# A change to a kernel

A Trainium2 kernel in Tile. Each change is traced through the code before it is run; then its result is given, and at the end why.

## The inputs

From the reference program:

~~~python
D_MODEL = 1024
BATCH = 1
SEQ = 512
DEPTH = 1
DEC_BATCH = 8
DEC_SEQ = 1
PAST_LEN = 4096
PAGE_SIZE = 128
FOX_HEADS = 8
FOX_HD = 64
FOX_W = FOX_HEADS * FOX_HD
GLA_HEADS = 4
GLA_DK = 64
GLA_DV = 128
GLA_K_W = GLA_HEADS * GLA_DK
GLA_V_W = GLA_HEADS * GLA_DV
GLA_RANK = 16
GLA_GATE_NORM = 16.0
GLA_CHUNK = 64
Q_BLOCK = 128
D_FF = 4 * D_MODEL
EPS = 1e-6
D_IN = 3 * FOX_W + FOX_HEADS + 2 * GLA_K_W + 2 * GLA_V_W + GLA_RANK + 2 * D_MODEL
kernel_name = 'fox_gla_gated_hybrid_step'
F32 = jnp.float32
_drawn_inputs = setup_inputs
def setup_inputs(seed: int = 0) -> dict:
    key = jax.random.key(seed)
    ks = jax.random.split(key, 24)
    n_pages = PAST_LEN // PAGE_SIZE
    n_used = DEC_BATCH * n_pages
    n_pool = n_used + max(1, n_used // 4)
    def nrm(k, shape, s):
        return jax.random.normal(k, shape, F32) * s
    def gain(k, n):
        return 1.0 + nrm(k, (DEPTH, n), 0.05)
    page_table = jax.random.permutation(ks[0], n_pool)[:n_used].reshape(DEC_BATCH, n_pages).astype(jnp.int32)
    return {
        'x_prompt': nrm(ks[1], (BATCH, SEQ, D_MODEL), 1.0),
        'x_sample': nrm(ks[2], (DEC_BATCH, DEC_SEQ, D_MODEL), 1.0),
        'cache_k': nrm(ks[3], (DEPTH, n_pool, PAGE_SIZE, FOX_HEADS, FOX_HD), 1.0),
        'cache_v': nrm(ks[4], (DEPTH, n_pool, PAGE_SIZE, FOX_HEADS, FOX_HD), 1.0),
        'cache_logf': jax.nn.log_sigmoid(nrm(ks[5], (DEPTH, n_pool, PAGE_SIZE, FOX_HEADS), 1.0) + 4.0),
        'state_gla': nrm(ks[6], (DEPTH, DEC_BATCH, GLA_HEADS, GLA_DK, GLA_DV), 0.3),
        'page_table': page_table,
        'g_pre_mix': gain(ks[7], D_MODEL),
        'w_in': nrm(ks[8], (DEPTH, D_MODEL, D_IN), D_MODEL ** -0.5),
        'b_f': jax.random.uniform(ks[9], (DEPTH, FOX_HEADS), F32, 2.0, 6.0),
        'w_alpha_up': nrm(ks[10], (DEPTH, GLA_RANK, GLA_K_W), GLA_RANK ** -0.5),
        'b_alpha': nrm(ks[11], (DEPTH, GLA_K_W), 0.1),
        'g_gla_norm': gain(ks[12], GLA_DV),
        'w_fox_out': nrm(ks[13], (DEPTH, FOX_W, D_MODEL), FOX_W ** -0.5),
        'w_gla_out': nrm(ks[14], (DEPTH, GLA_V_W, D_MODEL), GLA_V_W ** -0.5),
        'w_o': nrm(ks[15], (DEPTH, D_MODEL, D_MODEL), D_MODEL ** -0.5),
        'g_post_mix': gain(ks[16], D_MODEL),
        'g_pre_mlp': gain(ks[17], D_MODEL),
        'w_up': nrm(ks[18], (DEPTH, D_MODEL, D_FF), D_MODEL ** -0.5),
        'w_down': nrm(ks[19], (DEPTH, D_FF, D_MODEL), D_FF ** -0.5),
        'g_post_mlp': gain(ks[20], D_MODEL),
    }
def setup_inputs(seed=0):
    import zlib
    import numpy as np
    out = dict(_drawn_inputs(seed))
    spreads = {}
    factors = {}
    for name, (base, spread) in spreads.items():
        noise = np.random.default_rng([zlib.crc32(name.encode()), seed]).standard_normal(out[name].shape)
        drawn = base * np.exp(spread * noise) if base else spread * noise
        out[name] = __import__('jax').numpy.asarray(drawn.astype(out[name].dtype))
    for name, factor in factors.items():
        out[name] = (out[name] * factor).astype(out[name].dtype)
    return out
~~~

## The kernel

This version passes the check below. Parts that the changes do not touch are left out, as marked.

~~~python
from contextlib import ExitStack
import numpy as np
import concourse.bass as bass
import concourse.bass_isa as bass_isa
import concourse.tile as tile
from concourse import mybir
from concourse.masks import make_identity
F32 = mybir.dt.float32
F32R = mybir.dt.float32r
BF16 = mybir.dt.bfloat16
I32 = mybir.dt.int32
AF = mybir.ActivationFunctionType
ALU = mybir.AluOpType
AX = mybir.AxisListType
PSUM = bass.MemoryType.PSUM
RED = bass_isa.ReduceOp
D = 1024
T = 512
NB = 8
H = 8
GH = 4
FF = 4096
EPS = 1e-6
TS = T + NB
FP, LP = 2, 3
PA, PB, PC, PD, PE_ = 0.5, 1, 2, 2, 1.5
LK, LV = 1, 0
TO = 1
DPRI = 0
BU = dict(h=4, c8=9, wh=8, wl=8, raw=4, kk=2, kv=3, td=2, ts=4, qb=2, tj=1)
PK = 2
MERGED = 2
MS = 2
KJ = 2
NG = 32 // KJ
# ... lines 36 to 38 left out
C_Q, C_K, C_V, C_FL, C_QG, C_KG, C_VG, C_OG, C_LR, C_GF, C_GG = (
    0, 512, 1024, 1536, 1544, 1800, 2056, 2568, 3080, 3096, 4120)
def emit(tc, I, O):
    with ExitStack() as ctx:
        _emit(ctx, tc, I, O, MERGED)
def _emit(ctx, tc, I, O, merged):
    nc = tc.nc
    V, S, G, PE = nc.vector, nc.scalar, nc.gpsimd, nc.tensor
    const = ctx.enter_context(tc.tile_pool(name="const", bufs=1))
    sb = ctx.enter_context(tc.tile_pool(name="sb", bufs=1))
    pp = ctx.enter_context(tc.tile_pool(name="pp", bufs=1, space=PSUM))
    BUFS = BU
    PBUFS = dict(mm=3, x=3, d=1, dv=1)
    n_ = [0]
    def new(shape, tag, dt=F32, bufs=None):
        n_[0] += 1
        return sb.tile(shape, dt, tag=tag, name=f"{tag}_{n_[0]}", bufs=bufs or BUFS[tag])
    def c8(dt=F32, shape=None):
        return new(shape or [128, 4, 512], "c8", dt)
    def ps(tag):
        n_[0] += 1
        return pp.tile([128, 512], F32, tag=tag, name=f"p{tag}_{n_[0]}", bufs=PBUFS[tag])
    def cst(shape, name, dt=F32):
        return const.tile(shape, dt, tag=name, name=name)
    def small(shape, name, bufs=2, dt=F32):
        n_[0] += 1
        return sb.tile(shape, dt, tag=name, name=f"{name}_{n_[0]}", bufs=bufs)
    def mm(out, lhsT, rhs, start, stop):
        PE.matmul(out=out, lhsT=lhsT, rhs=rhs, start=start, stop=stop)
    ptab = cst([32, 8], "ptab", I32)
    nc.sync.dma_start(out=ptab, in_=I["page_table"].rearrange("b n -> n b"))
    xsamp = c8(shape=[8, 1024])
    nc.sync.dma_start(out=xsamp, in_=I["x_sample"].rearrange("b l d -> (b l) d"))
    xv = I["x_prompt"].rearrange("o (t p) d -> (o p) t d", p=128)
    xts = []
    for i in range(2):
        x = c8(shape=[128, 2, 1024])
        nc.sync.dma_start(out=x, in_=xv[:, 2 * i:2 * i + 2, :])
        xts.append(x)
    vecs = new([20, 128], "td")
    r0 = 0
    VEC = {}
    for nm, n in (("g_pre_mix", 8), ("g_pre_mlp", 8), ("b_alpha", 2), ("g_gla_norm", 1)):
        nc.sync.dma_start(out=vecs[r0:r0 + n, :], in_=I[nm].rearrange("o (k p) -> (o k) p", p=128))
        VEC[nm] = r0
        r0 += n
    bfc = cst([8, 1], "bfc")
    nc.sync.dma_start(out=bfc, in_=I["b_f"].rearrange("o h -> h o"))
    wau = cst([48, 256], "wau")
    nc.sync.dma_start(out=wau[32:48, :], in_=I["w_alpha_up"][0])
    ident = cst([128, 128], "ident")
    make_identity(nc, ident)
    idb = cst([128, 128], "idb", BF16)
    V.tensor_copy(out=idb, in_=ident)
    selp = new([32, 32, 4], "td")
    G.memset(selp, 0.0)
    G.affine_select(out=selp, in_=selp, pattern=[[-1, 32], [0, 4]], compare_op=ALU.not_equal, fill=1.0,
                    base=0, channel_multiplier=1)
    ip = cst([128, 1], "ip", I32)
    G.iota(ip, pattern=[[0, 1]], base=0, channel_multiplier=1)
    maskb = cst([128, 128], "maskb", BF16)
    G.memset(maskb, 0.0)
    G.affine_select(out=maskb, in_=maskb, pattern=[[-1, 128]], compare_op=ALU.is_ge, fill=-1e30,
                    base=0, channel_multiplier=1)
    sel = cst([128, 32], "sel")
    G.memset(sel, 0.0)
    for g in range(4):
        G.affine_select(out=sel[:, 0:8], in_=sel[:, 0:8], pattern=[[-1, 8]], compare_op=ALU.not_equal, fill=1.0,
                        base=-32 * g, channel_multiplier=1)
    tri = cst([128, 128], "tri")
    G.memset(tri, 1.0)
    G.affine_select(out=tri, in_=tri, pattern=[[-1, 128]], compare_op=ALU.is_ge, fill=0.0,
                    base=0, channel_multiplier=1)
    ones = cst([128, 1], "ones")
    V.memset(ones, 1.0)
    mhalf = cst([128, 4], "mhalf")
    V.memset(mhalf, -0.5)
    oh8 = ident[0:8, 0:8]
    it = cst([128, 32], "it", I32)
    G.iota(it, pattern=[[1, 32]], base=0, channel_multiplier=0)
    ip31 = cst([128, 1], "ip31", I32)
    V.tensor_scalar(out=ip31, in0=ip, scalar1=31, scalar2=None, op0=ALU.bitwise_and)
    xr = new([128, 32], "ts", I32)
    V.tensor_tensor(out=xr, in0=it, in1=ip31.to_broadcast([128, 32]), op=ALU.bitwise_xor)
    lmask = {}
    for lg in (4, 3, 2, 1, 0):
        a = cst([128, 32], f"lm{lg}", I32)
        b = new([128, 32], "td", I32)
        V.tensor_scalar(out=a, in0=xr, scalar1=lg, scalar2=None, op0=ALU.logical_shift_right)
        V.tensor_scalar(out=a, in0=a, scalar1=1, scalar2=None, op0=ALU.is_equal)
        V.tensor_scalar(out=b, in0=it, scalar1=lg, scalar2=1, op0=ALU.logical_shift_right, op1=ALU.bitwise_and)
        V.tensor_tensor(out=a, in0=a, in1=b, op=ALU.bitwise_and)
        lmask[lg] = a
    lmf = cst([128, 32], "lmf")
    V.tensor_copy(out=lmf, in_=lmask[4])
    ptf = cst([32, 8], "ptf")
    V.tensor_copy(out=ptf, in_=ptab)
    pi = ps("d")
    mm(pi[:, :8], selp.rearrange("a b c -> a (b c)"), ptf, True, True)
    ip3 = cst([128, 1], "ip3", I32)
    V.tensor_scalar(out=ip3, in0=ip, scalar1=3, scalar2=None, op0=ALU.bitwise_and)
    ip3f = cst([128, 1], "ip3f")
    V.tensor_copy(out=ip3f, in_=ip3)
    ixl = cst([128, 8], "ixl")
    V.tensor_scalar(out=ixl, in0=pi[:, :8], scalar1=4.0, scalar2=ip3f[:, 0:1], op0=ALU.mult, op1=ALU.add)
    ixli = cst([128, 8], "ixli", I32)
    V.tensor_copy(out=ixli, in_=ixl)
    i8f = cst([128, NG], "i8f")
    V.tensor_copy(out=i8f, in_=it[:, 0:NG])
    ixk = new([128, 8, NG], "td")
    V.scalar_tensor_tensor(out=ixk, in0=ixl[:, :, None].to_broadcast([128, 8, NG]), scalar=float(NG),
                           in1=i8f[:, None, :].to_broadcast([128, 8, NG]), op0=ALU.mult, op1=ALU.add)
    ixki = cst([128, 8, NG], "ixki", I32)
    V.tensor_copy(out=ixki, in_=ixk)
    lfv = I["cache_logf"].rearrange("l n (r j) h -> (l n r) (j h)", j=32)
    kvw = I["cache_k"].rearrange("l n (r j) h d -> (l n r) (j h d)", j=KJ)
    vvw = I["cache_v"].rearrange("l n (r j) h d -> (l n r) (j h d)", j=KJ)
    def logf_load(b):
        t = small([128, 32, 8], "lf8", 1)
        G.indirect_dma_start(out=t.rearrange("p k h -> p (k h)"), out_offset=None, in_=lfv,
                             in_offset=bass.IndirectOffsetOnAxis(ap=ixli[:, b:b + 1], axis=0))
        return t
    def page_load(view, b, g, tag):
        t = new([128, KJ * 512], tag)
        G.indirect_dma_start(out=t, out_offset=None, in_=view,
                             in_offset=bass.IndirectOffsetOnAxis(ap=ixki[:, b, g:g + 1], axis=0))
        return t
    vt = ps("d")
    PE.transpose(out=vt[:, :20], in_=vecs[:20, :], identity=ident[:20, :20]) if r0 == 20 else \
        PE.transpose(out=vt[:, :r0], in_=vecs[:r0, :], identity=ident[:r0, :r0])
    vcol = cst([128, 20], "vcol")
    V.tensor_copy(out=vcol[:, :r0], in_=vt[:, :r0])
    V.tensor_scalar(out=vcol[:, VEC["g_gla_norm"]:VEC["g_gla_norm"] + 1], in0=vcol[:, VEC["g_gla_norm"]:VEC["g_gla_norm"] + 1],
                    scalar1=0.5, scalar2=None, op0=ALU.mult)
    gpm, gpl, bal, ggl = (vcol[:, VEC[k]:VEC[k] + n] for k, n in
                          (("g_pre_mix", 8), ("g_pre_mlp", 8), ("b_alpha", 2), ("g_gla_norm", 1)))
    def rsqrt(ss, P, n, scale):
        a, r = (small([128, 16], f"rs{i}", 2)[:P, :n] for i in range(2))
        V.tensor_scalar(out=a, in0=ss, scalar1=scale, scalar2=EPS, op0=ALU.mult, op1=ALU.add)
        G.tensor_tensor(out=r, in0=a, in1=mhalf[:P, :n], op=ALU.pow)
        return r
    def split(raw, hi, lo):
        S.copy(out=hi, in_=raw)
        V.tensor_tensor(out=lo, in0=raw, in1=hi.bitcast(F32), op=ALU.subtract)
    def wview(name, r_0=0, r_1=None):
        w = I[name][0]
        w = w[r_0:r_1 or w.shape[0], :]
        return w.rearrange("(k p) n -> p k n", p=128)
    def wload(view, c0, tag="raw", pk=PK):
        raws = []
        for k in range(0, view.shape[1], pk):
            raw = new([128, pk, 256], tag)
            nc.sync.dma_start(out=raw, in_=view[:, k:k + pk, c0:c0 + 256])
            raws.append(raw)
        return raws
    def wsplit(raws):
        w = []
        for raw in raws:
            hi, lo = new(list(raw.shape), "wh", F32R), new(list(raw.shape), "wl", F32R)
            split(raw, hi, lo)
            w.append((hi, lo))
        return w
    plan, ready = [], []
    def want(view, c0, early=None):
        plan.append((view, c0, early))
    def prepare():
        view, c0, early = plan.pop(0)
        raws = wload(view, c0)
        x = early(raws) if early else None
        ready.append((wsplit(raws), x, raws))
    def take():
        while len(ready) < 2 and plan:
            prepare()
        return ready.pop(0)
    def dense_fm(out, w, m, xh, xl, nk, M=128):
        c = slice(m * 128, m * 128 + M)
        kp = nk // len(w)
        for k in range(nk):
            hi, lo = w[k // kp]
            mm(out, hi[:, k % kp, c], xh(k), k == 0, False)
            mm(out, hi[:, k % kp, c], xl(k), False, False)
            mm(out, lo[:, k % kp, c], xh(k), False, k == nk - 1)
    def dense_fm2(w, m, xh, xl, nk, M=128):
# ... lines 222 to 224 left out
        for r in (slice(0, 256), slice(256, TS)):
            p = ps("mm")
            o = p[:M, 0:r.stop - r.start]
            for k in range(nk):
# ... lines 229 to 231 left out
                mm(o, lo[:, k % kp, c], xh(k)[:, r], False, k == nk - 1)
            out.append(p)
        return out
    def dense_tok(out, w, t, xh, xl, nk):
        kp = nk // len(w)
        c = slice(t * 128, t * 128 + 128)
        for k in range(nk):
            hi, lo = w[k // kp]
            mm(out, xh(k)[:, c], hi[:, k % kp, :], k == 0, False)
            mm(out, xh(k)[:, c], lo[:, k % kp, :], False, False)
            mm(out, xl(k)[:, c], hi[:, k % kp, :], False, k == nk - 1)
    def sproj_ps(lhs, raws, tag="d"):
        p = ps(tag)
        pk = raws[0].shape[1]
        nk = pk * len(raws)
        for k in range(nk):
            g = slice(32 * (k % 4), 32 * (k % 4) + 32)
            mm(p[g, 0:256], lhs[:, k, :], raws[k // pk][:, k % pk, :], k < 4, k >= nk - 4)
        return p
    def sproj(lhs, raws, tag="d"):
        p = sproj_ps(lhs, raws, tag)
        e = new([128, 256], "td")
        S.copy(out=e, in_=p[:, 0:256])
        return e, p
    def gsum_fm(e, c0, n, out):
        mm(out, e[:, c0:c0 + n], sel[:, 0:8], True, True)
    def gsum_tok(e, out):
        mm(out, sel[:, 0:8], e, True, True)
    def norm_T(x, rs, gcol, th, tl, t, tag="d"):
        for i in range(2):
            h = new([128, 512], "td")
            S.activation(out=h, in_=x[:, i * 512:(i + 1) * 512], func=AF.Copy, scale=rs)
            p = ps(tag)
            for j in range(4):
                PE.transpose(out=p[:, j * 128:(j + 1) * 128], in_=h[:, j * 128:(j + 1) * 128], identity=ident)
            r = new([128, 4, 128], "td")
            V.tensor_tensor(out=r, in0=p.rearrange("p (j t) -> p j t", j=4),
                            in1=gcol[:, 4 * i:4 * i + 4, None].to_broadcast([128, 4, 128]), op=ALU.mult)
            c = slice(t * 128, t * 128 + 128)
            split(r, th[i][:, :, c], tl[i][:, :, c])
    def norm_T_sample(x, rs, gcol, out):
        p = ps("d")
        for i in range(2):
            h = new([8, 512], "td")
            V.tensor_scalar(out=h, in0=x[i][0:8, :], scalar1=rs, scalar2=None, op0=ALU.mult)
            for j in range(4):
                k = 4 * i + j
                PE.transpose(out=p[:, k * 8:k * 8 + 8], in_=h[:, j * 128:(j + 1) * 128], identity=ident[:8, :8])
        V.tensor_tensor(out=out[:, :, 0:8], in0=p[:, :64].rearrange("p (k b) -> p k b", b=8),
                        in1=gcol[:, :, None].to_broadcast([128, 8, 8]), op=ALU.mult)
    def sumsq(x, acc):
        j = new(list(x.shape), "tj", BF16)
        S.activation(out=j, in_=x, func=AF.Square, accum_out=acc)
    def htiles():
        return [[new([128, 4, TS], "h", F32R) for _ in range(2)] for _ in range(2)]
    hsT = cst([128, 8, 32], "hsT")
    G.memset(hsT, 0.0)
    hh, hl = htiles()
    sss = small([8, 1], "sss")
    sumsq(xsamp, sss)
    norm_T_sample([xsamp[:, 0:512], xsamp[:, 512:1024]], rsqrt(sss, 8, 1, 1.0 / D), gpm, hsT)
    for i in range(2):
        split(hsT[:, 4 * i:4 * i + 4, 0:8], hh[i][:, :, T:TS], hl[i][:, :, T:TS])
    xh = lambda k: hh[k // 4][:, k % 4, :]
    xl = lambda k: hl[k // 4][:, k % 4, :]
    def x_norm(t):
        x = xts[t // 2][:, t % 2, :]
        ssx = small([128, 1], "ssx")
        sumsq(x, ssx)
        norm_T(x, rsqrt(ssx, 128, 1, 1.0 / D), gpm, hh, hl, t)
    win = wview("w_in")
    def poly_logsig(dst, x, y, acc):
        V.scalar_tensor_tensor(out=y, in0=x, scalar=-1.0, in1=x, op0=ALU.mult, op1=ALU.max)
        S.activation(out=y, in_=y, func=AF.Exp, scale=-1.0)
        V.tensor_scalar(out=acc, in0=y, scalar1=LOG1P[9], scalar2=None, op0=ALU.mult)
        for k in range(8, -1, -1):
            V.scalar_tensor_tensor(out=acc, in0=acc, scalar=LOG1P[k], in1=y, op0=ALU.add, op1=ALU.mult)
        V.scalar_tensor_tensor(out=dst, in0=x, scalar=0.0, in1=acc, op0=ALU.min, op1=ALU.subtract)
    zraw = new([128, 8, 64], "ts")
    V.memset(zraw, 0.0)
    nc.sync.dma_start(out=zraw[:, :, 0:8], in_=win[:, :, C_FL:C_FL + 8])
    nc.sync.dma_start(out=zraw[:, :, 32:48], in_=win[:, :, C_LR:C_LR + 16])
    lr = cst([48, TS], "lr")
    lfs = cst([8, 8], "lfs")
    def gates_small():
        zhi, zlo = new([128, 8, 64], "ts", F32R), new([128, 8, 64], "ts", F32R)
        split(zraw, zhi, zlo)
        zw = [(zhi, zlo)]
        pz = dense_fm2(zw, 0, xh, xl, 8, M=64)
        S.copy(out=lr[32:48, 0:256], in_=pz[0][32:48, 0:256])
        S.copy(out=lr[32:48, 256:TS], in_=pz[1][32:48, 0:264])
        flx, fls = new([8, 512], "td"), small([8, 8], "lf", 3)
        S.activation(out=flx[:, 0:256], in_=pz[0][0:8, 0:256], func=AF.Identity, bias=bfc[:, 0:1])
        S.activation(out=flx[:, 256:512], in_=pz[1][0:8, 0:256], func=AF.Identity, bias=bfc[:, 0:1])
        S.activation(out=fls, in_=pz[1][0:8, 256:264], func=AF.Identity, bias=bfc[:, 0:1])
        p = ps("d")
        PE.transpose(out=p[0:8, 0:8], in_=fls, identity=ident[:8, :8])
        lfx, lfy, lfa = (small([8, 8], "lf", 3) for i in range(3))
        V.tensor_copy(out=lfx, in_=p[0:8, 0:8])
        poly_logsig(lfs, lfx, lfy, lfa)
        nc.sync.dma_start(out=O["logf_sample"].rearrange("o b l h -> (o b l) h"), in_=lfs)
        plf = ps("d")
        for t in range(4):
            PE.transpose(out=plf[:, t * 8:t * 8 + 8], in_=flx[:, t * 128:(t + 1) * 128], identity=ident[:8, :8])
        lft = cst([128, 4, 8], "lft")
        l3 = [small([128, 32], "lf3", 3) for _ in range(3)]
        V.tensor_copy(out=l3[0], in_=plf[:, 0:32])
        poly_logsig(lft.rearrange("p t h -> p (t h)"), *l3)
        nc.sync.dma_start(out=O["logf_prompt"].rearrange("o q (t p) h -> (o q p) t h", p=128), in_=lft)
        plb = ps("d")
        for t in range(4):
            PE.transpose(out=plb[0:8, t * 128:(t + 1) * 128], in_=lft[:, t, :], identity=ident)
        F1, nF1 = new([8, 512], "td"), new([8, 512], "td")
        V.tensor_tensor_scan(out=F1, data0=ones[0:8, 0:1].to_broadcast([8, 512]), data1=plb[0:8, :], initial=0.0,
                             op0=ALU.mult, op1=ALU.add)
        V.tensor_scalar(out=nF1, in0=F1, scalar1=-1.0, scalar2=None, op0=ALU.mult)
        for n in range(2):
            nc.sync.dma_start(out=qa[n][65:66, :, :], in_=F1[4 * n:4 * n + 4, :])
            nc.sync.dma_start(out=ka[n][64:65, :, :], in_=nF1[4 * n:4 * n + 4, :])
    qa, ka = [c8(), c8()], [c8(), c8()]
    for n in range(2):
        G.memset(qa[n][64:66, :, :], 1.0)
        G.memset(ka[n][64:66, :, :], 1.0)
    qs = lr[0:8, 0:512]
    qd = ctx.enter_context(tc.tile_pool(name="dr", bufs=1, space=bass.MemoryType.DRAM)).tile([8, 512], F32, name="qd")
    lnt = cst([8, 8], "lnt")
    vsT = cst([128, 4, 8], "vsT")
    vtok = c8()
    kov = O["k_prompt"].rearrange("o q (t p) h d -> (o q p) t (h d)", p=128)
    def q_new(n, raws):
        e, p = sproj(hsT, raws)
        gsum_tok(e, p[0:8, 256:512])
        c = slice(n * 256, n * 256 + 256)
        S.activation(out=qs[:, c], in_=p[0:8, 256:512], func=AF.Copy, scale=0.125)
        nc.sync.dma_start(out=qd[:, c], in_=qs[:, c])
    def heads(dst, m, r, p, scale):
        for e in range(2):
            S.activation(out=dst[0:64, 2 * m + e, r], in_=p[e * 64:e * 64 + 64, 0:256], func=AF.Copy, scale=scale)
    def dense_half(w, m, r, xh, xl, nk):
        p = ps("mm")
        dense_fm(p[:, 0:r.stop - r.start], w, m, lambda k: xh(k)[:, r], lambda k: xl(k)[:, r], nk)
        return p
    def fox_q():
        ws = [take()[0], take()[0]]
        for r in (slice(0, 256), slice(256, 512)):
            for n in range(2):
                for m in range(2):
                    heads(qa[n], m, r, dense_half(ws[n], m, r, xh, xl, 8), 0.125)
                    yield
    def fox_k(n):
        w = take()[0]
        pt = ps("d")
        for m in range(2):
            p0, p1 = dense_fm2(w, m, xh, xl, 8)
            heads(ka[n], m, slice(0, 256), p0, 1.0)
            sT = small([128, 8], "sT", 2)
            S.copy(out=sT, in_=p1[:, 256:264])
            heads(ka[n], m, slice(256, 512), p1, 1.0)
            PE.transpose(out=pt[0:8, m * 128:(m + 1) * 128], in_=sT, identity=ident)
            yield
        ks = new([8, 256], "td")
        S.copy(out=ks, in_=pt[0:8, 0:256])
        nc.sync.dma_start(out=O["k_sample"].rearrange("o b l h d -> (o b l) (h d)")[:, n * 256:(n + 1) * 256], in_=ks)
        qk = new([8, 256], "td")
        V.tensor_tensor(out=qk, in0=qs[:, n * 256:(n + 1) * 256], in1=ks, op=ALU.mult)
        V.tensor_reduce(out=lnt[:, 4 * n:4 * n + 4], in_=qk.rearrange("p (h d) -> p h d", d=64), axis=AX.X, op=ALU.add)
        for t2 in range(2):
            p = ps("d")
            for t in range(2):
                for h in range(4):
                    PE.transpose(out=p[:, t * 256 + h * 64:t * 256 + h * 64 + 64],
                                 in_=ka[n][0:64, h, (2 * t2 + t) * 128:(2 * t2 + t + 1) * 128], identity=ident[:64, :64])
            kt = new([128, 2, 256], "td")
            S.copy(out=kt.rearrange("p a b -> p (a b)"), in_=p)
            nc.sync.dma_start(out=kov[:, 2 * t2:2 * t2 + 2, n * 256:(n + 1) * 256], in_=kt)
    def v_new(n, raws):
        e, p = sproj(hsT, raws)
        gsum_tok(e, p[0:8, 0:256])
        for j in range(2):
            gsum_fm(e, j * 128, 128, p[:, 256 + 8 * j:264 + 8 * j])
        vs = new([8, 256], "td")
        S.copy(out=vs, in_=p[0:8, 0:256])
        nc.sync.dma_start(out=O["v_sample"].rearrange("o b l h d -> (o b l) (h d)")[:, n * 256:(n + 1) * 256], in_=vs)
        V.tensor_copy(out=vsT[:, 2 * n:2 * n + 2, :].rearrange("p a b -> p (a b)"), in_=p[:, 256:272])
    def fox_v(n):
        w = take()[0]
        for a in range(2):
            p = ps("mm")
            for j in range(2):
                dense_tok(p[:, j * 256:(j + 1) * 256], w, 2 * a + j, xh, xl, 8)
            S.copy(out=vtok[:, 2 * a:2 * a + 2, n * 256:(n + 1) * 256], in_=p.rearrange("p (j c) -> p j c", j=2))
            yield
        if n:
            nc.sync.dma_start(out=O["v_prompt"].rearrange("o q (t p) h d -> (o q p) t (h d)", p=128), in_=vtok)
    M_all, dsum, lnb = (cst([128, 8, 8], n) for n in ("M_all", "dsum", "lnb"))
    rst = cst([128, 8, 32], "rst")
    V.memset(rst, 1.0)
    V.memset(rst[:, :, 0:1], 0.0)
    def new_scores():
        dg = small([8, 8, 8], "dg", 1)
        V.tensor_tensor(out=dg, in0=lnt[:, None, :].to_broadcast([8, 8, 8]), in1=oh8[:, :, None].to_broadcast([8, 8, 8]), op=ALU.mult)
        p = ps("d")
        mm(p[:, 0:64], ones[0:8, 0:1].to_broadcast([8, 128]), dg.rearrange("p a b -> p (a b)"), True, True)
        V.tensor_copy(out=lnb.rearrange("p a b -> p (a b)"), in_=p[:, 0:64])
    def past_bias(b, lf):
        bias = small([128, 8, 32], "bias", 1)
        S.copy(out=bias, in_=lf.rearrange("p k h -> p h k"))
        V.tensor_tensor_scan(out=bias.rearrange("p h k -> p (h k)"), data0=rst.rearrange("p h k -> p (h k)"),
                             data1=bias.rearrange("p h k -> p (h k)"), initial=0.0, op0=ALU.mult, op1=ALU.add)
        lt = small([128, 8], "lt", 2)
        V.tensor_copy(out=lt, in_=bias[:, :, 31])
        p = ps("dv")
        mm(p[:, 0:8], tri, lt, True, False)
        mm(p[:, 0:8], oh8[:, b:b + 1].to_broadcast([8, 128]), lfs, False, True)
        V.tensor_tensor(out=bias, in0=p[:, 0:8, None].to_broadcast([128, 8, 32]), in1=bias, op=ALU.subtract)
        return bias
# ... lines 448 to 451 left out
    def decode():
        steps = [(b, g) for b in range(NB + 1) for g in range(NG)]
        pk, pv_, vs = [], [], []
        lf = logf_load(0)
        bias = None
        for i, (b, g) in enumerate(steps):
            for q, look, view, o, tag in ((pk, LK, kvw, 0, "kk"), (pv_, LV, vvw, 1, "kv")):
                while len(q) <= look and i + len(q) < len(steps):
                    b_, g_ = steps[i + len(q)]
                    q.append(page_load(view, b_ - o, g_, tag) if 0 <= b_ - o < NB else None)
            K, Vt = pk.pop(0), pv_.pop(0)
            if g == 0:
                if b < NB:
                    qb = new([128, 512], "qb")
                    nc.sync.dma_start(out=qb, in_=qd[b:b + 1, :].broadcast_to([128, 512]))
                    sc = small([128, 256], "sc", 2)
                    if b > 0:
# ... lines 469 to 471 left out
            if b < NB:
                K3 = K.rearrange("p (j x) -> p j x", j=KJ)
                V.tensor_tensor(out=K3, in0=K3, in1=qb[:, None, :].to_broadcast([128, KJ, 512]), op=ALU.mult)
                V.tensor_reduce(out=sc[:, g * 8 * KJ:(g + 1) * 8 * KJ], in_=K.rearrange("p (x d) -> p x d", d=64),
                                axis=AX.X, op=ALU.add)
            if b > 0:
                vs.append(Vt)
                if len(vs) * KJ == 4:
                    for j in range(4):
# ... lines 481 to 483 left out
                    vs.clear()
            if g == NG // 2 and 0 < b < NB - 1:
                lf = logf_load(b + 1)
            yield
            if g < NG - 1:
                continue
            if b == 0:
                bias = past_bias(0, lf)
                lf = logf_load(1)
            if b > 0:
                ev = new([128, 512], "ts")
                S.copy(out=ev, in_=pv)
                p = pv
# ... lines 497 to 515 left out
        V.tensor_tensor(out=pn, in0=lnb, in1=M_all, op=ALU.subtract)
        S.activation(out=pn, in_=pn, func=AF.Exp)
# ... lines 518 to 520 left out
        V.tensor_tensor(out=den, in0=p[:, 0:64].rearrange("p (a b) -> p a b", b=8), in1=pn, op=ALU.add)
        V.reciprocal(out=den, in_=den)
# ... lines 523 to 532 left out
    def pump(n):
        owed[0] += n
        while owed[0] >= 1 and (scored[0] or count[0] < NG):
            owed[0] -= 1
            count[0] += 1
            tc.cur_priority += DPRI
            if next(dec, "end") == "end":
                over[0] = True
            tc.cur_priority -= DPRI
    def fox(a):
# ... lines 543 to 548 left out
        for u in range(len(units) + 2):
# ... lines 550 to 565 left out
            if 1 <= u <= len(units):
# ... lines 567 to 572 left out
                PT = new([128, 512], "ts")
                S.copy(out=PT[:, :n], in_=sp[:, :n])
                st[u - 1] = sp, PT, rsum
            if u < len(units):
# ... lines 577 to 583 left out
                P = new([128, 512], "ts")
# ... lines 585 to 636 left out
    def gla_levels():
        T1 = gl["qk"]
        AT = gl["AT"] = c8(shape=[128, 16, 128])
# ... lines 640 to 713 left out
    def vo_new(is_v, n, raws):
        e, pr = sproj(hsT, raws)
        for j in range(2):
            R = slice((2 * n + j) * 32, (2 * n + j) * 32 + 32)
            mm(pr[R, 0:128], sel, e[:, j * 128:(j + 1) * 128], True, True)
        R = slice(n * 64, n * 64 + 64)
        S.copy(out=vrow[R, 0:128] if is_v else vrow[R, 128:256], in_=pr[R, 0:128])
        if is_v:
            gsum_tok(e, pr[0:8, 256:512])
            S.copy(out=vgs[:, n * 256:(n + 1) * 256], in_=pr[0:8, 256:512])
# ... lines 724 to 741 left out
    def gla_out():
# ... lines 743 to 746 left out
        for c in range(4):
# ... lines 748 to 776 left out
            for h in range(GH):
                sumsq(o_[:, h, :], ssg[:, h:h + 1])
            rg = rsqrt(ssg, 128, 4, 1.0 / 128)
            for h in range(GH):
                V.scalar_tensor_tensor(out=o_[:, h, :], in0=o_[:, h, :], scalar=rg[:, h:h + 1],
                                       in1=sg[:, c, h * 128:(h + 1) * 128], op0=ALU.mult, op1=ALU.mult)
            p = ps("x")
            for h in range(GH):
                PE.transpose(out=p[:, h * 128:(h + 1) * 128], in_=o_[:, h, :], identity=ident)
            p3 = p.rearrange("p (h t) -> p h t", h=4)
            S.activation(out=yh[:, :, cs], in_=p3, func=AF.Copy, scale=ggl[:, 0:1])
            V.scalar_tensor_tensor(out=yl[:, :, cs], in0=p3, scalar=ggl[:, 0:1], in1=yh[:, :, cs].bitcast(F32),
                                   op0=ALU.mult, op1=ALU.subtract)
            yield
        for e in range(2):
            nc.sync.dma_start(out=O["gla_state_prompt"].rearrange("o q (a e) k v -> e (o q k) a v", e=2)[e],
                              in_=st[E2[e], :, e * 128:(e + 1) * 128])
    ysT = cst([128, 4, 32], "ysT")
    def gla_sample():
        S0 = c8(shape=[128, 16, 128])
        nc.sync.dma_start(out=S0, in_=I["state_gla"].rearrange("o b (a e) k v -> (o e k) (b a) v", e=2))
        eas = cst([128, 2, 8], "eas")
        S.activation(out=eas, in_=las, func=AF.Exp, scale=1.0 / 16)
        Qm = new([128, 2, 256], "ts")
        G.memset(Qm, 0.0)
        V.tensor_tensor(out=Qm[:, :, 0:256:33], in0=sq[:, 0:2, :], in1=eas, op=ALU.mult)
# ... lines 803 to 805 left out
        V.tensor_tensor(out=pq[:, :, 0:8], in0=sq[:, 0:2, :], in1=sq[:, 2:4, :], op=ALU.mult)
        pvo = ps("x")
        po = ps("x")
        for h in range(GH):
            r = slice((h % 2) * 64, (h % 2) * 64 + 64)
            R = slice(h * 32, h * 32 + 32)
            for b in range(NB):
                mm(po[R, 0:128], Qm4[r, h // 2, b, :], S0[r, b * 2 + h // 2, :], b == 0, b == 7)
        for h in range(GH):
            r = slice((h % 2) * 64, (h % 2) * 64 + 64)
            R = slice(h * 32, h * 32 + 32)
            mm(pvo[R, 0:1], pq[r, h // 2, :], ones[r, 0:1], True, True)
        S.copy(out=vrow[:, 256:257], in_=pvo[:, 0:1])
        os_ = new([128, 128], "ts")
        V.scalar_tensor_tensor(out=os_, in0=vrow[:, 0:128], scalar=vrow[:, 256:257], in1=po[:, 0:128],
                               op0=ALU.mult, op1=ALU.add)
        sss = small([128, 1], "sss2")
        sumsq(os_, sss)
        rg = rsqrt(sss, 128, 1, 1.0 / 128)
        sgs = new([128, 128], "ts")
        S.activation(out=sgs, in_=vrow[:, 128:256], func=AF.Tanh, scale=0.5)
        V.scalar_tensor_tensor(out=sgs, in0=sgs, scalar=1.0, in1=vrow[:, 128:256], op0=ALU.add, op1=ALU.mult)
        V.scalar_tensor_tensor(out=os_, in0=os_, scalar=rg, in1=sgs, op0=ALU.mult, op1=ALU.mult)
        p = ps("x")
        PE.transpose(out=p[:, 0:128], in_=os_, identity=ident)
        V.tensor_scalar(out=ysT.rearrange("p a b -> p (a b)"), in0=p[:, 0:128], scalar1=ggl[:, 0:1], scalar2=None,
                        op0=ALU.mult)
        yield
        for b4 in range(4):
            km = new([8, 2, 256], "ts")
            V.tensor_tensor(out=km, in0=kst[:, None, :].to_broadcast([8, 2, 256]),
                            in1=oh8[:, 2 * b4:2 * b4 + 2, None].to_broadcast([8, 2, 256]), op=ALU.mult)
# ... lines 838 to 849 left out
            yield
        nc.sync.dma_start(out=O["gla_state_sample"].rearrange("o b (a e) k v -> (o e k) (b a) v", e=2), in_=S0)
    sgf, tgs = cst([128, 8, 8], "sgf"), cst([128, 8, 8], "tgs")
    wfo, wgo = wview("w_fox_out"), wview("w_gla_out")
# ... lines 854 to 857 left out
    def gate_f(n):
        if n % 2 == 0:
            uu.append(c8())
        w = take()[0]
        u_ = [uu[n // 2][:, 2 * (n % 2) + m, :] for m in range(2)]
# ... lines 863 to 871 left out
    def tanh2(w, m, out, new_):
        p0, p1 = dense_fm2(w, m, xh, xl, 8)
        S.activation(out=out[:, 0:256], in_=p0[:, 0:256], func=AF.Tanh, scale=0.5)
        S.activation(out=out[:, 256:512], in_=p1[:, 0:256], func=AF.Tanh, scale=0.5)
        S.activation(out=new_, in_=p1[:, 256:264], func=AF.Tanh, scale=0.5)
    def gate_g(n):
        if n % 2 == 0:
            ug.append(c8())
        w = take()[0]
        for m in range(2):
            tanh2(w, m, ug[n // 2][:, 2 * (n % 2) + m, :], tgs[:, 2 * n + m, :])
            yield
    def g_new(n, raws):
        e, p = sproj(ysT, raws)
        for j in range(2):
            gsum_fm(e, j * 128, 128, p[:, j * 8:j * 8 + 8])
        d = tgs[:, 2 * n:2 * n + 2, :]
        V.tensor_scalar(out=d, in0=d, scalar1=0.5, scalar2=0.5, op0=ALU.mult, op1=ALU.add)
        V.tensor_tensor(out=d, in0=d, in1=p[:, 0:16].rearrange("p (a b) -> p a b", b=8), op=ALU.mult)
    def mix(n):
        if n % 2 == 0:
            uh.append(c8(F32R))
            ul.append(c8(F32R))
        w = take()[0]
        for m in range(2):
# ... lines 897 to 902 left out
            hi = uh[n // 2][:, j, :]
            S.activation(out=hi, in_=u_, func=AF.Copy, scale=0.5)
            V.scalar_tensor_tensor(out=ul[n // 2][:, j, :], in0=u_, scalar=0.5, in1=hi.bitcast(F32), op0=ALU.mult,
                                   op1=ALU.subtract)
            yield
    side = []
    def beside(n):
        for _ in range(n):
            while side and next(side[0][1], "end") == "end":
                side.pop(0)
    def run(gen, nside=1, ndec=1):
        for _ in gen:
            beside(nside)
            pump(ndec)
    def drain(*names):
        while any(n in names for n, _ in side):
            beside(1)
    wo, wup, wdn = wview("w_o"), wview("w_up"), wview("w_down")
    for n in range(2):
        want(win, C_Q + n * 256, lambda raws, n=n: q_new(n, raws))
    for n in range(2):
        want(win, C_K + n * 256)
        want(win, C_V + n * 256, lambda raws, n=n: v_new(n, raws))
    for c0 in (C_QG, C_KG):
        want(win, c0)
    for is_v in (True, False):
        for n in range(2):
            want(win, (C_VG if is_v else C_OG) + n * 256, lambda raws, n=n, is_v=is_v: vo_new(is_v, n, raws))
    for n in range(4):
        want(win, C_GF + n * 256)
        want(wfo, n * 256)
    for n0 in (0, 2):
        for n in (n0, n0 + 1):
            want(win, C_GG + n * 256)
        for n in (n0, n0 + 1):
            want(wgo, n * 256, lambda raws, n=n: g_new(n, raws))
    for n in range(4):
        want(wo, n * 256)
    for c in range(4):
        for n in range(4):
            want(wup, c * 1024 + n * 256)
        for n in range(4):
            want(wdn[:, c * 8:c * 8 + 8, :], n * 256)
    prepare()
    prepare()
    x_norm(0)
    x_norm(1)
    q_ = fox_q()
    for i in range(4):
        next(q_)
        if i in (0, 1):
            x_norm(2 + i)
        pump(PA)
    run(q_, 0, PA)
    gates_small()
    run(fox_k(0), 0, PA)
    run(fox_v(0), 0, PA)
    side.append(("fox0", fox(0)))
    run(fox_k(1), FP, PB)
    new_scores()
    scored[0] = True
    run(fox_v(1), FP, PB)
    side.append(("fox1", fox(1)))
    run(gla_qk(0), FP, PB)
    run(gla_qk(1), FP, PB)
    side.append(("levels", gla_levels()))
    for n in range(2):
        run(gla_vo(True, n), FP, PB)
    for n in range(2):
        run(gla_vo(False, n), FP, PB)
    side.append(("new", gla_sample()))
    side.append(("gla", gla_out()))
    drain("fox0", "fox1")
    for n in range(4):
# ... lines 977 to 985 left out
    uxl = lambda k: ul[k // 4][:, k % 4, :]
    yg = [c8(shape=[128, 2, 1024]), c8(shape=[128, 2, 1024])]
    x2 = []
    for i in range(2):
        x = c8(shape=[128, 2, 1024])
        nc.sync.dma_start(out=x, in_=xv[:, 2 * i:2 * i + 2, :])
        x2.append(x)
    row = lambda tiles, t: tiles[t // 2][:, t % 2, :]
    def gslice(name, c0, n, P=128):
        g = new([128, 512], "td")
        nc.sync.dma_start(out=g[:P, :n], in_=I[name][:, c0:c0 + n].broadcast_to([P, n]))
        return g[:P, :n]
    def post(name, xh, xl, nk, take_, each, ssp, fin):
        for n in range(4 - TO):
            w = take_(n)
            gb = gslice(name, n * 256, 256) if name else None
            for a in range(2):
                p = ps("mm")
# ... lines 1004 to 1009 left out
        c0, cn = (4 - TO) * 256, TO * 256
        gb = gslice(name, c0, cn) if name else None
        for t in range(4):
            p = ps("mm")
# ... lines 1014 to 1020 left out
    def wo_each(t, c0, n, p, gb, i):
        sumsq(p, ssp[:, t, i:i + 1])
        V.tensor_tensor(out=row(yg, t)[:, c0:c0 + n], in0=p, in1=gb, op=ALU.mult)
    h2, l2 = htiles()
    def wo_fin(t):
        s1, s2 = small([128, 1], "ss1"), small([128, 1], "ss2")
        V.tensor_reduce(out=s1, in_=ssp[:, t, 0:5 - TO], axis=AX.X, op=ALU.add)
        x = row(x2, t)
        V.scalar_tensor_tensor(out=x, in0=row(yg, t), scalar=rsqrt(s1, 128, 1, 1.0 / D), in1=x, op0=ALU.mult,
                               op1=ALU.add)
        sumsq(x, s2)
        norm_T(x, rsqrt(s2, 128, 1, 1.0 / D), gpl, h2, l2, t, "x")
    run(post("g_post_mix", uxh, uxl, 8, lambda n: take()[0], wo_each, ssp, wo_fin), 0, PD)
    mxh = lambda k: h2[k // 4][:, k % 4, :]
    mxl = lambda k: l2[k // 4][:, k % 4, :]
    ts_ = c8(shape=[128, 64, 32])
    G.memset(ts_, 0.0)
    aS, uS, h2S = ts_[:, 0:32, :], ts_[:, 32:40, :], ts_[:, 40:48, :]
    new_ = {}
    half = lambda t, n: t[n // 2][0:8, (n % 2) * 256:(n % 2) * 256 + 256]
    def sload(view, c0):
        return wload(view, c0, "kv", 4)
    def sample_sum(x, s):
        s_ = small([8, 2], "s2_")
        for i in range(2):
            sumsq(x[i][0:8, :], s_[:, i:i + 1])
        V.tensor_tensor(out=s, in0=s_[:, 0:1], in1=s_[:, 1:2], op=ALU.add)
    def sample_post(y, gname, x):
        s1 = small([8, 1], "s1s")
        sample_sum(y, s1)
        r = rsqrt(s1, 8, 1, 1.0 / D)
        for i in range(2):
            gb = gslice(gname, i * 512, 512, 8)
            V.scalar_tensor_tensor(out=y[i][0:8, :], in0=y[i][0:8, :], scalar=r, in1=gb, op0=ALU.mult, op1=ALU.mult)
            V.tensor_tensor(out=x[i][0:8, :], in0=x[i][0:8, :], in1=y[i][0:8, :], op=ALU.add)
    def sample_mix():
        x, y = new_["x"], new_["y"] = [[new([8, 512], "ts") for _ in range(2)] for _ in range(2)]
        V.tensor_scalar(out=sgf, in0=sgf, scalar1=0.5, scalar2=0.5, op0=ALU.mult, op1=ALU.add)
        acc = new([128, 2, 512], "kk")
        new_["acc"] = [acc[:, 0, :], acc[:, 1, :]]
        for i in range(2):
            nc.sync.dma_start(out=x[i], in_=I["x_sample"].rearrange("b l d -> (b l) d")[:, i * 512:(i + 1) * 512])
        for n in range(4):
            e, p = sproj(oS, sload(wfo, n * 256), "x")
# ... lines 1065 to 1079 left out
        yield
        rs = rsqrt(s2, 8, 1, 1.0 / D)
        norm_T_sample(x, rs, gpl, h2S)
        for i in range(2):
            split(h2S[:, 4 * i:4 * i + 4, 0:8], h2[i][:, :, T:TS], l2[i][:, :, T:TS])
        yield
    def sample_act(c, n, p):
        e = new([128, 256], "td")
        S.copy(out=e, in_=p[:, 0:256])
        for j in range(2):
            gsum_fm(e, j * 128, 128, p[:, j * 8:j * 8 + 8])
        r = small([128, 2, 8], "ru", 2)
        S.activation(out=r, in_=p[:, 0:16].rearrange("p (a b) -> p a b", b=8), func=AF.Relu)
        f = c * 8 + n * 2
        V.tensor_tensor(out=aS[:, f:f + 2, 0:8], in0=r, in1=r, op=ALU.mult)
    first = [True] * 4
    def sample_acc(n, p):
        d = new_["acc"][n // 2][:, (n % 2) * 256:(n % 2) * 256 + 256]
        if first[n]:
            S.copy(out=d, in_=p[:, 0:256])
        else:
            V.tensor_tensor(out=d, in0=p[:, 0:256], in1=d, op=ALU.add)
        first[n] = False
    def sample_mlp():
        for c in range(merged):
            for n in range(4):
                sample_act(c, n, sproj_ps(h2S, sload(wup, c * 1024 + n * 256), "x"))
                yield
            for n in range(4):
                sample_acc(n, sproj_ps(aS[:, c * 8:c * 8 + 8, :], sload(wdn[:, c * 8:c * 8 + 8, :], n * 256), "x"))
                yield
    def up(c, ah, al):
        def act(p, r, d, l, n):
            S.activation(out=r[:, 0:n], in_=p[:, 0:n], func=AF.Relu)
            S.activation(out=d, in_=r[:, 0:n], func=AF.Square)
            S.activation(out=r[:, 0:n], in_=r[:, 0:n], func=AF.Square)
            V.tensor_tensor(out=l, in0=r[:, 0:n], in1=d.bitcast(F32), op=ALU.subtract)
        dst = lambda f, r: (ah[f // 4][:, f % 4, r], al[f // 4][:, f % 4, r])
        for n in range(4):
            w = take()[0]
            if c == 0 and n == 0:
                for r in (slice(0, 256), slice(256, 512)):
                    for m in range(2):
                        act(dense_half(w, m, r, mxh, mxl, 8), new([128, 512], "td"), *dst(m, r), 256)
                    yield
                continue
# ... lines 1126 to 1140 left out
        def take_(n):
            w, _, raws = take()
            if c >= merged:
                sample_acc(n, sproj_ps(aS[:, c * 8:c * 8 + 8, :], raws, "x"))
            if c == 3 and n == 3:
                sample_end()
            return w
        def each(t, c0, n, p, gb, i):
            d = row(acc2, t)[:, c0:c0 + n]
            if c == 0:
                S.copy(out=d, in_=p)
            else:
                V.tensor_tensor(out=d, in0=p, in1=d, op=ALU.add)
            if c == 3:
                sumsq(d, ssp[:, t, i:i + 1])
                V.tensor_tensor(out=d, in0=d, in1=gb, op=ALU.mult)
        def fin(t):
            s1 = small([128, 1], "ss1")
            V.tensor_reduce(out=s1, in_=ssp[:, t, 0:5 - TO], axis=AX.X, op=ALU.add)
            r1 = rsqrt(s1, 128, 1, 1.0 / D)
            for i in range(2):
                x = row(x2, t)[:, i * 512:(i + 1) * 512]
                V.scalar_tensor_tensor(out=x, in0=row(acc2, t)[:, i * 512:(i + 1) * 512], scalar=r1, in1=x,
                                       op0=ALU.mult, op1=ALU.add)
                nc.sync.dma_start(out=yv[:, t, i * 512:(i + 1) * 512], in_=x)
# ... lines 1166 to 1168 left out
    def sample_end():
        drain("mlp")
        y, x = new_["y"], new_["x"]
        for n in range(2):
            p = ps("x")
            mm(p[0:8, :], sel[:, 0:8], new_["acc"][n], True, True)
            S.copy(out=y[n][0:8, :], in_=p[0:8, :])
        sample_post(y, "g_post_mlp", x)
        for i in range(2):
            nc.sync.dma_start(out=O["y_sample"].rearrange("b l d -> (b l) d")[:, i * 512:(i + 1) * 512], in_=x[i][0:8, :])
    def dense_mlp(gen, n):
        for _ in gen:
            pump(n)
            if over[0] and not started[0]:
                started[0] = True
                side.append(("mix", sample_mix()))
            beside(MS)
# ... lines 1186 to 1202 left out
_INS = ["x_prompt", "x_sample", "cache_k", "cache_v", "cache_logf", "state_gla", "page_table", "g_pre_mix", "w_in",
        "b_f", "w_alpha_up", "b_alpha", "g_gla_norm", "w_fox_out", "w_gla_out", "w_o", "g_post_mix", "g_pre_mlp",
        "w_up", "w_down", "g_post_mlp"]
_OUTS = [("y_prompt", (1, 512, 1024)), ("y_sample", (8, 1, 1024)), ("k_prompt", (1, 1, 512, 8, 64)),
# ... lines 1207 to 1209 left out
def kernel(**inputs):
# ... lines 1211 to 1214 left out
    for name in _INS:
        a = np.ascontiguousarray(inputs[name])
        arrays[f"in_{name}"] = a
        ins[name] = nc.dram_tensor(f"in_{name}", a.shape, mybir.dt.from_np(a.dtype), kind="ExternalInput").ap()
    for name, shape in _OUTS:
        outs[name] = nc.dram_tensor(f"out_{name}", shape, F32, kind="ExternalOutput").ap()
# ... lines 1221 to 1225 left out
~~~

## The check

Each version is built for the chip and then run in the instruction-level simulator with its race detector on. The run must end, and the outputs must be finite and agree with the reference within bounds. A version can fail by a data race, a semaphore race, a deadlock, NaN or inf, wrong values, a read of memory that it has not written, or a refusal by the build. The simulator fills memory that was never written with NaN and refuses most reads of bytes that still belong to an earlier tile. Tile gives a tile its slot at its first write; tiles of one tag take their slots in the order in which the code first writes them, while other ready work may be reordered; a deadlock over slots is found when the kernel is built.

## Change 1, to the kernel above

~~~diff
--- before.py
+++ after.py
@@ -71,26 +71,37 @@
     nc.sync.dma_start(out=xsamp, in_=I["x_sample"].rearrange("b l d -> (b l) d"))
     xv = I["x_prompt"].rearrange("o (t p) d -> (o p) t d", p=128)
     xts = []
-    for i in range(2):
-        x = c8(shape=[128, 2, 1024])
-        nc.sync.dma_start(out=x, in_=xv[:, 2 * i:2 * i + 2, :])
-        xts.append(x)
-    vecs = new([20, 128], "td")
+    def x_load(t):
+        if t % 2 == 0:
+            xts.append(c8(shape=[128, 2, 1024]))
+        nc.sync.dma_start(out=xts[-1][:, t % 2, :], in_=xv[:, t, :])
+    x_load(0)
+    vecs = new([20, 128], "kv")
     r0 = 0
     VEC = {}
     for nm, n in (("g_pre_mix", 8), ("g_pre_mlp", 8), ("b_alpha", 2), ("g_gla_norm", 1)):
         nc.sync.dma_start(out=vecs[r0:r0 + n, :], in_=I[nm].rearrange("o (k p) -> (o k) p", p=128))
         VEC[nm] = r0
         r0 += n
+    for t in range(1, 4):
+        x_load(t)
     bfc = cst([8, 1], "bfc")
-    nc.sync.dma_start(out=bfc, in_=I["b_f"].rearrange("o h -> h o"))
     wau = cst([48, 256], "wau")
-    nc.sync.dma_start(out=wau[32:48, :], in_=I["w_alpha_up"][0])
     ident = cst([128, 128], "ident")
     make_identity(nc, ident)
+    mhalf = cst([128, 4], "mhalf")
+    V.memset(mhalf, -0.5)
+    vt = ps("d")
+    PE.transpose(out=vt[:, :r0], in_=vecs[:r0, :], identity=ident[:r0, :r0])
+    vcol = cst([128, 20], "vcol")
+    V.tensor_copy(out=vcol[:, :r0], in_=vt[:, :r0])
+    V.tensor_scalar(out=vcol[:, VEC["g_gla_norm"]:VEC["g_gla_norm"] + 1], in0=vcol[:, VEC["g_gla_norm"]:VEC["g_gla_norm"] + 1],
+                    scalar1=0.5, scalar2=None, op0=ALU.mult)
+    gpm, gpl, bal, ggl = (vcol[:, VEC[k]:VEC[k] + n] for k, n in
+                          (("g_pre_mix", 8), ("g_pre_mlp", 8), ("b_alpha", 2), ("g_gla_norm", 1)))
     idb = cst([128, 128], "idb", BF16)
     V.tensor_copy(out=idb, in_=ident)
-    selp = new([32, 32, 4], "td")
+    selp = new([32, 32, 4], "kv")
     G.memset(selp, 0.0)
     G.affine_select(out=selp, in_=selp, pattern=[[-1, 32], [0, 4]], compare_op=ALU.not_equal, fill=1.0,
                     base=0, channel_multiplier=1)
@@ -111,8 +122,6 @@
                     base=0, channel_multiplier=1)
     ones = cst([128, 1], "ones")
     V.memset(ones, 1.0)
-    mhalf = cst([128, 4], "mhalf")
-    V.memset(mhalf, -0.5)
     oh8 = ident[0:8, 0:8]
     it = cst([128, 32], "it", I32)
     G.iota(it, pattern=[[1, 32]], base=0, channel_multiplier=0)
@@ -123,7 +132,7 @@
     lmask = {}
     for lg in (4, 3, 2, 1, 0):
         a = cst([128, 32], f"lm{lg}", I32)
-        b = new([128, 32], "td", I32)
+        b = new([128, 32], "qb", I32)
         V.tensor_scalar(out=a, in0=xr, scalar1=lg, scalar2=None, op0=ALU.logical_shift_right)
         V.tensor_scalar(out=a, in0=a, scalar1=1, scalar2=None, op0=ALU.is_equal)
         V.tensor_scalar(out=b, in0=it, scalar1=lg, scalar2=1, op0=ALU.logical_shift_right, op1=ALU.bitwise_and)
@@ -145,7 +154,7 @@
     V.tensor_copy(out=ixli, in_=ixl)
     i8f = cst([128, NG], "i8f")
     V.tensor_copy(out=i8f, in_=it[:, 0:NG])
-    ixk = new([128, 8, NG], "td")
+    ixk = new([128, 8, NG], "kv")
     V.scalar_tensor_tensor(out=ixk, in0=ixl[:, :, None].to_broadcast([128, 8, NG]), scalar=float(NG),
                            in1=i8f[:, None, :].to_broadcast([128, 8, NG]), op0=ALU.mult, op1=ALU.add)
     ixki = cst([128, 8, NG], "ixki", I32)
@@ -163,15 +172,6 @@
         G.indirect_dma_start(out=t, out_offset=None, in_=view,
                              in_offset=bass.IndirectOffsetOnAxis(ap=ixki[:, b, g:g + 1], axis=0))
         return t
-    vt = ps("d")
-    PE.transpose(out=vt[:, :20], in_=vecs[:20, :], identity=ident[:20, :20]) if r0 == 20 else \
-        PE.transpose(out=vt[:, :r0], in_=vecs[:r0, :], identity=ident[:r0, :r0])
-    vcol = cst([128, 20], "vcol")
-    V.tensor_copy(out=vcol[:, :r0], in_=vt[:, :r0])
-    V.tensor_scalar(out=vcol[:, VEC["g_gla_norm"]:VEC["g_gla_norm"] + 1], in0=vcol[:, VEC["g_gla_norm"]:VEC["g_gla_norm"] + 1],
-                    scalar1=0.5, scalar2=None, op0=ALU.mult)
-    gpm, gpl, bal, ggl = (vcol[:, VEC[k]:VEC[k] + n] for k, n in
-                          (("g_pre_mix", 8), ("g_pre_mlp", 8), ("b_alpha", 2), ("g_gla_norm", 1)))
     def rsqrt(ss, P, n, scale):
         a, r = (small([128, 16], f"rs{i}", 2)[:P, :n] for i in range(2))
         V.tensor_scalar(out=a, in0=ss, scalar1=scale, scalar2=EPS, op0=ALU.mult, op1=ALU.add)
@@ -259,8 +259,10 @@
         mm(out, sel[:, 0:8], e, True, True)
     def norm_T(x, rs, gcol, th, tl, t, tag="d"):
         for i in range(2):
-            h = new([128, 512], "td")
-            S.activation(out=h, in_=x[:, i * 512:(i + 1) * 512], func=AF.Copy, scale=rs)
+            h = x[:, i * 512:(i + 1) * 512]
+            if rs is not None:
+                h = new([128, 512], "td")
+                S.activation(out=h, in_=x[:, i * 512:(i + 1) * 512], func=AF.Copy, scale=rs)
             p = ps(tag)
             for j in range(4):
                 PE.transpose(out=p[:, j * 128:(j + 1) * 128], in_=h[:, j * 128:(j + 1) * 128], identity=ident)
@@ -272,7 +274,7 @@
     def norm_T_sample(x, rs, gcol, out):
         p = ps("d")
         for i in range(2):
-            h = new([8, 512], "td")
+            h = new([8, 512], "ts")
             V.tensor_scalar(out=h, in0=x[i][0:8, :], scalar1=rs, scalar2=None, op0=ALU.mult)
             for j in range(4):
                 k = 4 * i + j
@@ -296,9 +298,10 @@
     xl = lambda k: hl[k // 4][:, k % 4, :]
     def x_norm(t):
         x = xts[t // 2][:, t % 2, :]
-        ssx = small([128, 1], "ssx")
+        ssx = small([128, 1], "ssx", 4)
         sumsq(x, ssx)
-        norm_T(x, rsqrt(ssx, 128, 1, 1.0 / D), gpm, hh, hl, t)
+        V.tensor_scalar(out=x, in0=x, scalar1=rsqrt(ssx, 128, 1, 1.0 / D), scalar2=None, op0=ALU.mult)
+        norm_T(x, None, gpm, hh, hl, t, "x")
     win = wview("w_in")
     def poly_logsig(dst, x, y, acc):
         V.scalar_tensor_tensor(out=y, in0=x, scalar=-1.0, in1=x, op0=ALU.mult, op1=ALU.max)
@@ -309,10 +312,13 @@
         V.scalar_tensor_tensor(out=dst, in0=x, scalar=0.0, in1=acc, op0=ALU.min, op1=ALU.subtract)
     zraw = new([128, 8, 64], "ts")
     V.memset(zraw, 0.0)
-    nc.sync.dma_start(out=zraw[:, :, 0:8], in_=win[:, :, C_FL:C_FL + 8])
-    nc.sync.dma_start(out=zraw[:, :, 32:48], in_=win[:, :, C_LR:C_LR + 16])
     lr = cst([48, TS], "lr")
     lfs = cst([8, 8], "lfs")
+    def small_loads():
+        nc.sync.dma_start(out=zraw[:, :, 0:8], in_=win[:, :, C_FL:C_FL + 8])
+        nc.sync.dma_start(out=zraw[:, :, 32:48], in_=win[:, :, C_LR:C_LR + 16])
+        nc.sync.dma_start(out=bfc, in_=I["b_f"].rearrange("o h -> h o"))
+        nc.sync.dma_start(out=wau[32:48, :], in_=I["w_alpha_up"][0])
     def gates_small():
         zhi, zlo = new([128, 8, 64], "ts", F32R), new([128, 8, 64], "ts", F32R)
         split(zraw, zhi, zlo)
@@ -943,10 +949,11 @@
             want(wup, c * 1024 + n * 256)
         for n in range(4):
             want(wdn[:, c * 8:c * 8 + 8, :], n * 256)
+    x_norm(0)
     prepare()
+    x_norm(1)
     prepare()
-    x_norm(0)
-    x_norm(1)
+    small_loads()
     q_ = fox_q()
     for i in range(4):
         next(q_)
~~~

### Trace

1. The diff, in order.
 - `x_load(t)` replaces two 2-token-tile loads with four loads; tag `c8`, still two tiles.
 - `vecs` moves from tag `td` to `kv`; its loads sit between `x_load(0)` and `x_load(1)`.
 - The loads of `bfc` and `wau` move out, into `small_loads`.
 - `mhalf`, `vt`, `vcol` and `gpm, gpl, bal, ggl` move up, behind `make_identity`; PSUM tag `d`.
 - `selp` and `ixk` go from `td` to `kv`, and the mask temporary `b` from `td` to `qb`.
 - `norm_T` accepts `rs` None and transposes `x` itself.
 - `norm_T_sample`'s `h` goes from `td` to `ts`.
 - `x_norm` takes four `ssx` slots, scales `x` in place on VectorE, and uses PSUM tag `x`.
 - The `zraw` loads move into `small_loads`.
 - The tail becomes `x_norm(0)`, `prepare()`, `x_norm(1)`, `prepare()`, `small_loads()`.

2. `x_load` by hand. t=0: 0 % 2 == 0 appends tile A, writes `A[:, 0, :]` from `xv[:, 0, :]`, both [128, 1024]. t=1: `xts[-1]` is A, slot 1. t=2: appends B, writes `B[:, 0, :]`. t=3: `B[:, 1, :]`. `x_norm(t)` reads `xts[t // 2][:, t % 2, :]`, the same mapping. Every row is written before its reader, and `x_norm(0)` comes after all four calls. The `c8` order is xsamp, A, B, qa, ka, qa, ka, vtok: eight tiles against nine slots, so none of them waits for a release.

3. `vecs`. The rows written are 8+8+2+1 = 19, so r0 = 19. The transpose reads `vecs[:r0, :]` with `ident[:r0, :r0]`; the old conditional for r0 == 20 would have taken the same branch. Could it precede `ident`? `make_identity(nc, ident)` is one line above `mhalf`. The output `vt[:, :19]` is copied to `vcol[:, :19]`. Then `VEC["g_gla_norm"]` = 18, so column 18 is halved once; the old block is deleted, so it is not halved twice. The slices are 0:8, 8:16, 16:18 and 18:19, all written.

4. PSUM tag `d`, one slot. The order is now vt, then pi. `vt` ends at the `vcol` copy, which is written before `pi = ps("d")` and depends on nothing in `pi`. `pi`'s last reader is `ixl`. Next comes `norm_T_sample`'s p, which reads `gpm` from `vcol`, already written. No cycle.

5. Tag `kv`, three slots of KJ*512*4 = 4096 bytes. vecs needs 512 bytes, selp 32*4*4 = 512, ixk 8*16*4 = 512. The first three writes take three free slots. The fourth is the first `page_load(..., "kv")`, which needs vecs released. Its last reader is the transpose in step 3, which waits only on sync DMAs and `ident`. Could the Pool queue hold that up? `make_identity` is earlier than any gather, and the gather itself also needs `ixki`. Later gathers need selp (last read by the `pi` matmul) and ixk (last read by the `ixki` copy), both issued before decode. No cycle. The matmul reads selp on 32 partitions against `ptf` [32, 8], unchanged.

6. Tag `qb`, two slots of 2048 bytes. Five `b` tiles of 128 bytes go by: lg=4 slot 0, lg=3 slot 1, lg=2 reuses slot 0 once lg=4's `bitwise_and` has read it, and so on to lg=0. Each is written and read on VectorE before the next-but-one is needed. Decode's `qb` comes after all of them. The results stay in the separate `a` constants.

7. Tag `ts`, four slots. The order is xr, h, h, zraw, zhi, zlo. xr is last read by the lg=0 shift; the two h tiles end with their transposes. zraw takes the fourth slot at its memset and stays until `gates_small`. zhi then needs xr's slot and zlo an h slot; both are released. h is 512 fp32 = 2048 bytes, the same as zraw's 8*64*4. No growth.

8. `norm_T` with None. `h` is an AP over fp32 SBUF, `h[:, j*128:(j+1)*128]` is [128, 128], a legal TensorE operand with the fp32 identity. Is it the scaled data? The preceding line writes `out=x` on VectorE over all 1024 columns; transposes of i=0 and i=1 read after it in the trace, and Tile records that read-after-write. The raw sum of squares is taken first: `sumsq(x, ssx)` reads x on ScalarE, and the in-place write is ordered behind it as a write-after-read. The scale is not applied again, since the activation is skipped. `wo_fin` still passes a real `rs` and takes the old branch.

9. In-place scaling and the 2-port mode. The Trainium skill's VectorE page warns that a partial overlap of output and input goes wrong because port 1 writes the second half while port 0 reads the first. Here input and output are the same addresses element for element, so each port overwrites only the element it has read. The pointer scalar is [128, 1] fp32 from `rsqrt`, on the same start partition 0. It is consumed immediately; two later `rsqrt` calls would be needed to recycle its slot, and those wait for its reader. Does anyone need unscaled x? The residual path reloads `x2` from `xv`, so no.

10. PSUM tag `x`, three banks. `x_norm(0)` and `x_norm(1)` use two tiles each; each dies at the multiply into `r`. `x_norm(2)` and `x_norm(3)` run inside the fox_q loop, with decode pumping only while `count[0] < NG`, i.e. b = 0. The line assigning `pv` is left out; it is used only for b > 0, which is later. No fox unit has been appended to `side` yet. Thus nothing visible holds an `x` bank for long.

11. Tag `td`, two slots. The order is now r, r (x_norm 0), e (q_new 0), r, r, e. Each r ends with its split and each e with `gsum_tok`. q_new's `ps("d")` no longer competes with x_norm. `e` needs `hsT` and raws only. The raw tag has four slots: prepare 1's four loads of PK=2 rows wait for the split and sproj reads of prepare 0, which are earlier in the code and depend on nothing later.

12. The moved loads. `bfc` is read as bias in `gates_small`, called after fox_q, and `small_loads()` precedes fox_q. `wau[32:48]` has no visible reader before `gla_qk` (partly left out), which runs later still. `zraw`: the memset precedes the two column loads, tracked as write-after-write on 0:8 and 32:48; the reader `split(zraw, ...)` is in `gates_small`. `mhalf` is written before the first `rsqrt`. All names exist before their first call.

13. fox_q's first four trips use columns 0:256, filled by x_norm(0) and x_norm(1), both before `fox_q()` runs. Columns 256:512 come at the fifth trip, after x_norm(3) at i = 1. The order is preserved.

14. Weighing: no slot cycle, unwritten read or doubled scale was found. The riskiest new access is the transpose of `x` scaled in place; `V.tensor_scalar(out=x, in0=x, ...)` before `norm_T(x, None, ...)` closes it with an exact overlap and tracked dependencies. The forecast is a pass.

Verdict before the run: it passes the check (chance of passing: 92 in 100).

### Result

The version deadlocked.

~~~text
DeadlockException: Deadlock detected!
Tile kv_1666_9793 (needed by I-9794, InstDMACopy from kernel.py::191) is waiting for a slot of tag 'kv' of pool 'sb' (bufs=3); all of that tag's slots are held by kv_1660_9771, kv_1661_9773, kv_1665_9791.
Tile ts_1607_9409 (needed by I-9410, InstTensorScalarPtr from kernel.py::278) is waiting for a slot of tag 'ts' of pool 'sb' (bufs=4); all of that tag's slots are held by ts_1531_8998, ts_1532_8999, ts_1533_9000, ts_1534_9001.
Tile raw_1719_10120 (needed by I-10121, InstDMACopy from kernel.py::191) is waiting for a slot of tag 'raw' of pool 'sb' (bufs=4); all of that tag's slots are held by raw_1685_9914, raw_1686_9916, raw_1687_9918, raw_1688_9920.
Tile wh_1689_9922 (needed by I-9924, InstTensorCopy from kernel.py::181) is waiting for a slot of tag 'wh' of pool 'sb' (bufs=8); all of that tag's slots are held by wh_1627_9560, wh_1629_9564, wh_1631_9568, wh_1633_9572, wh_1647_9692, wh_1649_9696, wh_1651_9700, wh_1653_9704.
If the tiles on a line above must be live at the same time, raise bufs= for their tag or give some of them another tag.
  line 1228, in kernel: with tile.TileContext(nc, schedule_with_timeline_sim=True) as tc:
~~~

## Trying a fix

Tile ts_1607 is wanted by the `V.tensor_scalar` of `norm_T_sample` (kernel.py::278), while ts_1531 to ts_1534 hold all four `ts` slots. Those four consecutive tiles match the `x` and `y` pairs that `sample_mix` allocates; `sample_post` uses both pairs in `sample_end`. Change 1 moved `h` from `td` to `ts`, and step 7 counted only the first caller. The second, `norm_T_sample(x, rs, gpl, h2S)`, asks for a fifth tile, yet `sample_end` first drains `mlp`, whose `sproj_ps(h2S, ...)` needs that call's output. The `kv` line (kernel.py::191) fits weight loads queued behind it; the `raw` and `wh` lines are likely consequences. A repair can give the late `h` another tag. Choosing the tag per caller keeps `ts` in the prologue; a fifth `ts` slot would cost space.

~~~diff
--- before.py
+++ after.py
@@ -272,8 +272,8 @@
             c = slice(t * 128, t * 128 + 128)
             split(r, th[i][:, :, c], tl[i][:, :, c])
-    def norm_T_sample(x, rs, gcol, out):
+    def norm_T_sample(x, rs, gcol, out, tag="td"):
         p = ps("d")
         for i in range(2):
-            h = new([8, 512], "ts")
+            h = new([8, 512], tag)
             V.tensor_scalar(out=h, in0=x[i][0:8, :], scalar1=rs, scalar2=None, op0=ALU.mult)
             for j in range(4):
@@ -292,5 +292,5 @@
     sss = small([8, 1], "sss")
     sumsq(xsamp, sss)
-    norm_T_sample([xsamp[:, 0:512], xsamp[:, 512:1024]], rsqrt(sss, 8, 1, 1.0 / D), gpm, hsT)
+    norm_T_sample([xsamp[:, 0:512], xsamp[:, 512:1024]], rsqrt(sss, 8, 1, 1.0 / D), gpm, hsT, "ts")
     for i in range(2):
         split(hsT[:, 4 * i:4 * i + 4, 0:8], hh[i][:, :, T:TS], hl[i][:, :, T:TS])
~~~

The late call again takes `td`, as in the version that passed, so `x` and `y` may keep all four `ts` slots. The early call keeps `ts`, where only `xr` is older and no `x` or `y` exists. Both tags already hold 2048-byte tiles, so no space is added. The remaining risk is a second fault hidden by the deadlock, in the new prologue order or the in-place scaling; the printed code shows none, so a pass is likely. Chance of passing: 93 in 100.

The patched version passed the check.

The run confirms that, with the late `h` back on `td`, the order over slots can be built and every output passes; it was not run on a chip. The patch cures the fault for the check. It gives up the move to `ts` for the call in `sample_mix` only, and the prologue call keeps it. No run tested the prologue hunk alone. The line that puts `mlp` on `side` is left out; that this name stands for `sample_mlp` is read from `drain("mlp")` and from the generator's name.

## Why change 1 failed

The message gives the rule that decides the case: a tile cannot start while all slots of its tag are held, and if their release depends on that tile, no order exists. Before the change `h` came from `td`, a tag that the four `x` and `y` tiles do not occupy, so this call could always finish whatever those tiles kept of `ts`.

On a chip. The build stops while the instructions are being ordered, so no program exists and nothing reaches a chip.

The trace in hindsight. Step 7 went wrong. It listed the `ts` order as "xr, h, h, zraw, zhi, zlo", as if `norm_T_sample` ran only in the prologue. Its "No growth" concerns the bytes of a slot and is true, but says nothing of how many tiles are live. The tag change applied to every call, and the call in `sample_mix` is printed, as is the earlier line of `sample_mix` that takes four `ts` tiles against `ts=4`.

Step 8 did look at the later caller `wo_fin` of `norm_T`, but the same search was not made for `norm_T_sample`. Step 14's "no slot cycle" therefore left out the second call. The patched version changes the tag at that call alone and passes, so the prologue order traced in step 7 held.

To carry over. When a change moves a helper's temporary to another pool tag, list every caller and, at each one, count the tiles of the new tag whose release must wait for the call. They must leave the helper enough of the tag's `bufs` slots for the temporaries that it needs at once.
